# A change to a kernel

A Trainium2 kernel in Tile. Each change is traced through the code before it is run; then its result is given, and at the end why.

## The inputs

From the reference program:

~~~python
D_MODEL = 1024
BATCH = 1
SEQ = 1024
DEPTH = 2
GRID_W = 64
CTX_LEN = 256
N_HEADS = 4
HEAD_DIM = 64
V_DIM = 2 * HEAD_DIM
QK_WIDTH = N_HEADS * 2 * HEAD_DIM
ATTN_WIDTH = N_HEADS * V_DIM
SSM_WIDTH = D_MODEL // 4
SSM_P = 16
SSM_G = SSM_WIDTH // SSM_P
SSM_N = 64
FNET_WIDTH = D_MODEL // 4
FNET_G = 4
FNET_C = FNET_WIDTH // FNET_G
MIX_WIDTH = ATTN_WIDTH + SSM_WIDTH + FNET_WIDTH
IN_WIDTH = 2 * QK_WIDTH + ATTN_WIDTH + SSM_WIDTH + FNET_WIDTH
D_FF = 4 * D_MODEL
Q_BLOCK = 128
ROPE_BASE = 10000.0
EPS = 1e-6
kernel_name = 'hybrid_diffattn_s5_fnet_dit_block'
~~~

The reference program's inputs, by name, type and shape:

~~~text
x: float32 [1, 1024, 1024]
c: float32 [1, 1024]
ctx: float32 [1, 256, 1024]
c_ctx: float32 [1024]
w_mod: float32 [2, 1024, 6144]
b_mod: float32 [2, 6144]
g_norm1: float32 [2, 1024]
w_in: float32 [2, 1024, 2048]
g_qnorm: float32 [2, 64]
g_knorm: float32 [2, 64]
lam_q1: float32 [2, 64]
lam_k1: float32 [2, 64]
lam_q2: float32 [2, 64]
lam_k2: float32 [2, 64]
g_subln: float32 [2, 128]
ssm_a_re: float32 [2, 2, 16, 64]
ssm_a_im: float32 [2, 2, 16, 64]
ssm_log_dt: float32 [2, 2, 16]
ssm_b_re: float32 [2, 2, 16, 64, 16]
ssm_b_im: float32 [2, 2, 16, 64, 16]
ssm_c_re: float32 [2, 2, 16, 16, 64]
ssm_c_im: float32 [2, 2, 16, 16, 64]
ssm_d: float32 [2, 256]
w_glu: float32 [2, 256, 256]
b_glu: float32 [2, 256]
w_fnet: float32 [2, 4, 64, 64]
w_out: float32 [2, 1024, 1024]
g_norm2: float32 [2, 1024]
w_ff1: float32 [2, 1024, 4096]
w_ff2: float32 [2, 4096, 1024]
~~~

## The kernel

This version passes the check below. Parts that the changes do not touch are left out, as marked.

~~~python
import math
from itertools import chain
from contextlib import ExitStack, contextmanager, nullcontext
import numpy as np
import concourse.bacc as bacc
import concourse.bass as bass
import concourse.tile as tile
from concourse import mybir
from concourse.bass_utils import run_bass_kernel_spmd
from concourse.masks import make_identity
F32 = mybir.dt.float32
F32R = mybir.dt.float32r
BF16 = mybir.dt.bfloat16
I32 = mybir.dt.int32
AF = mybir.ActivationFunctionType
ALU = mybir.AluOpType
AX = mybir.AxisListType
DEPTH = 2
D = 1024
SEQ = 1024
CTX = 256
TOK = SEQ + CTX
NH = 4
DH = 64
SG = 16
SN = 64
SP = 16
NCH = TOK // 8
FF = 4096
EPS = 1e-6
KD = D // 128
GROUPS = ((0, 512), (512, 512), (1024, 256))
_INS = ('x', 'c', 'ctx', 'c_ctx', 'w_mod', 'b_mod', 'g_norm1', 'w_in', 'g_qnorm', 'g_knorm',
# ... lines 34 to 39 left out
    row = (t // 64).astype(np.float32)[..., None]
# ... lines 41 to 58 left out
class Block:
    def __init__(self, ctx, tc, io, out):
        self.tc, self.nc, self.io, self.out = tc, tc.nc, io, out
        self.pools = {}
        self.n = 0
        self.smtag = 'sm'
        ctx.enter_context(self.scope(cst=1, psm=1, s5=16, kv=4, w4=8, r2=3, t2=4))
        self.pools['pd'] = ctx.enter_context(tc.tile_pool(name='pd', bufs=1, space=bass.MemoryType.DRAM))
    @contextmanager
    def scope(self, psum=None, **bufs):
        old = dict(self.pools)
        with ExitStack() as ctx:
            for n, b in bufs.items():
                self.pools[n] = ctx.enter_context(self.tc.tile_pool(name=self.nm(n + '_'), bufs=b, reuse_waits='tile'))
            for n, b in (psum or {}).items():
                self.pools[n] = ctx.enter_context(self.tc.tile_pool(
                    name=self.nm(n + '_'), bufs=b, space=bass.MemoryType.PSUM, reuse_waits='tile'))
            yield
        self.pools = old
    def dense(self, f, **bufs):
        return self.scope(psum={'b': 8 - f, 'f': f}, **bufs)
    def nm(self, s):
        self.n += 1
        return f'{s}{self.n}'
    def tl(self, pool, shape, dt=F32):
        return self.pools[pool].tile(list(shape), dt, tag=pool, name=self.nm(pool + '_t'))
    def s5(self, shape, dt=F32):
        return self.tl('s5', shape, dt)
    def w4(self, shape, dt=F32):
        return self.tl('w4', shape, dt)
    def r2(self, shape=(128, 512), dt=F32):
        return self.tl('r2', shape, dt)
    def t2(self, shape=(128, 512), dt=F32):
        return self.tl('t2', shape, dt)
    def bg(self, shape, dt=F32):
        return self.tl('bg', shape, dt)
    def pb(self, shape=(128, 512)):
        return self.tl('b', shape)
    def pf(self, shape=(128, 512)):
        return self.tl('f' if 'f' in self.pools else 'b', shape)
    def psmall(self, shape, tag, bufs, dt=F32):
        return self.pools['psm'].tile(list(shape), dt, tag=tag, name=self.nm(tag), bufs=bufs)
    def sm(self, cols, dt=F32):
        return self.psmall([128, 32], self.smtag, 5, dt)[:, 0:cols]
    def c1(self, shape, name, dt=F32):
        return self.pools['cst'].tile(list(shape), dt, tag=name, name=self.nm(name))
    def dram(self, shape, name):
        return self.pools['pd'].tile(list(shape), F32, tag=name, name=name)
    def rsqrt(self, x, y, n):
        self.nc.gpsimd.tensor_tensor(y, x, self.mhalf[:, 0:n], ALU.pow)
    def exp_exact(self, out, x, n):
        v = self.nc.vector
        k, r, p = (self.sm(n) for _ in range(3))
        e = self.sm(n, I32)
        v.tensor_scalar(r, x, -87.0, 88.7, ALU.max, ALU.min)
        v.tensor_scalar(k, r, 1.4426950408889634, 12582912.0, ALU.mult, ALU.add)
        v.tensor_scalar(k, k, -12582912.0, None, ALU.add)
# ... lines 116 to 122 left out
    def cmul(self, eng, o, a, b, t):
        eng.tensor_tensor(t[0], a[0], b[0], ALU.mult)
        eng.tensor_tensor(t[1], a[1], b[1], ALU.mult)
        eng.tensor_tensor(t[2], a[0], b[1], ALU.mult)
        eng.tensor_tensor(t[3], a[1], b[0], ALU.mult)
        eng.tensor_tensor(o[0], t[0], t[1], ALU.subtract)
        eng.tensor_tensor(o[1], t[2], t[3], ALU.add)
    def split(self, raw, h, l, eng=None):
        self.nc.scalar.copy(h, raw)
        (eng or self.nc.vector).tensor_tensor(l, raw, h, ALU.subtract)
    def load_raw(self):
        nc, io = self.nc, self.io
        dma = nc.sync.dma_start
        scr = self.bg((128, 11, 32))
        ab = self.bg((32, 2, 128))
        rows = self.bg((128, 128))
        bm = self.bg((96, 128))
        small = []
# ... lines 141 to 143 left out
        for l in range(2):
            for d in range(2):
                small.append((scr[d * 64:d * 64 + 64, 2, l * 16:l * 16 + 16], io['ssm_log_dt'][l, d:d + 1].to_broadcast([64, 16])))
        small.append((rows[0:8], io['c'].rearrange('o (k p) -> (o k) p', p=128)))
        small.append((rows[8:16], io['c_ctx'].rearrange('(k p) -> k p', p=128)))
        o = 16
        for n, m in (('g_norm1', 16), ('g_norm2', 16), ('b_glu', 4)):
            small.append((rows[o:o + m], io[n].rearrange('l (k p) -> (l k) p', p=128)))
            o += m
        small.append((rows[52:54], io['g_subln']))
        small.append((bm, io['b_mod'].rearrange('l (k p) -> (l k) p', p=128)))
        xv = io['x'].rearrange('o (c i) d -> (o c) i d', i=8)
        cv = io['ctx'].rearrange('o (c i) d -> (o c) i d', i=8)
        raw = []
        for t in range(10):
# ... lines 159 to 165 left out
            for a, b in small[t * 2:t * 2 + 2]:
                dma(a, b)
        return raw, rows, bm, scr, ab
    def setup(self, rows, bm):
        nc, io = self.nc, self.io
        self.idn = self.c1([128, 128], 'idn')
# ... lines 172 to 176 left out
        th = self.bg((16, 128))
        nc.scalar.activation(th, rows[0:16], AF.Tanh, scale=0.5)
        nc.vector.scalar_tensor_tensor(rows[0:16], th, 1.0, rows[0:16], ALU.add, ALU.mult)
        p = self.pb((128, 54))
        nc.tensor.transpose(p, rows[0:54], self.idn[0:54, 0:54])
        self.vc = self.c1([128, 54], 'vc')
        nc.vector.tensor_copy(self.vc, p)
# ... lines 184 to 195 left out
        self.am = [[self.c1([128, KD, 2], f'am{l}{j}') for j in range(2)] for l in range(DEPTH)]
        self.XD = self.dram([KD, 128, TOK], 'XD')
        self.MD = self.dram([KD, 128, TOK], 'MD')
        self.QD = self.dram([10, 2, 128, 512], 'QD')
        self.KD = self.dram([NH, 2, 128, TOK], 'KD')
        self.UF = self.dram([TOK, 512], 'UF')
        self.HD = self.dram([SG, SP, 8, NCH], 'HD')
        self.PD = [self.dram([8, 128, 2, 4, 128], f'PD{l}') for l in range(DEPTH)]
# ... lines 204 to 208 left out
    def lambdas(self):
# ... lines 210 to 215 left out
        for j in range(2):
            nc.vector.tensor_tensor(pr[:, j], lam[:, 2 * j], lam[:, 2 * j + 1], ALU.mult)
        s = self.sm(4)
        nc.vector.reduce_sum(s.rearrange('p (j l) -> p j l', j=2), pr, axis=AX.X)
        e = self.sm(4)
        self.exp_exact(e, s, 4)
        self.nlam = self.c1([128, 2], 'nlam')
# ... lines 223 to 227 left out
    def xtiles(self):
        t = [self.tl('kv', [128, 2, TOK]) for _ in range(4)]
        return [t[k // 2][:, k % 2] for k in range(KD)]
    def load_x(self, raws):
        nc, io = self.nc, self.io
        X = self.xtiles()
        ssq = self.c1([128, 10], 'ssq0')
        rb = []
        for g, (s, w) in enumerate(GROUPS):
            nt = w // 128
            raw = raws[g * 4:g * 4 + nt]
            for t, r in enumerate(raw):
                jk = self.tl('qk', [128, D], BF16)
                nc.scalar.activation(jk, r, AF.Square, accum_out=ssq[:, g * 4 + t:g * 4 + t + 1])
            for k in range(KD):
                p = self.pb()
# ... lines 244 to 247 left out
                else:
                    nc.scalar.copy(X[k][:, s:s + w], p[:, :w])
        ms, rs = self.sm(10), self.sm(10)
        nc.vector.tensor_scalar(ms, ssq, 1.0 / D, EPS, ALU.mult, ALU.add)
        self.rsqrt(ms, rs, 10)
# ... lines 253 to 255 left out
    def mod_apply(self, l, j0, nb, pv):
# ... lines 257 to 262 left out
        for m, gn in ((1, self.gn1), (4, self.gn2)):
            lo, hi = max(j0, m * 8), min(j0 + nb, m * 8 + 8)
            if lo < hi:
                nc.vector.scalar_tensor_tensor(self.am[l][m // 4][:, lo - m * 8:hi - m * 8], self.mod[l][:, lo:hi, :], 1.0,
                                               gn[:, l, lo - m * 8:hi - m * 8].unsqueeze(2).to_broadcast([128, hi - lo, 2]),
                                               ALU.add, ALU.mult)
    def mod_first(self, l):
# ... lines 270 to 277 left out
        for b in range(2):
            ps = [self.pf((4, 512)) for _ in range(2)]
            for k in range(KD):
# ... lines 281 to 287 left out
                nc.scalar.copy(w[0], raw)
                (nc.gpsimd if k % 3 == 1 and b * KD + k < 13 else nc.vector).tensor_tensor(w[1], raw, w[0], ALU.subtract)
                for j in range(2):
                    for e in range(2):
                        nc.tensor.matmul(ps[j], cs[:, k], w[e][:, j * 512:j * 512 + 512],
                                         start=(k == 0 and e == 0), stop=(k == KD - 1 and e == 1))
            pt = self.pb((128, 8, 4))
            for j in range(2):
# ... lines 296 to 299 left out
            self.mod_apply(l, b * 8, 8, pt)
    def mod_rest(self, l, blocks, wt, at, dve, n=512, gate=False):
        nc, io = self.nc, self.io
        nb = n // 128
        def reduce(b, acc):
            if gate:
                r = self.sm(8).rearrange('p (i v) -> p i v', v=2)
                for v in range(2):
                    p = self.pf((128, 4, 128))
                    for i in range(nb):
                        nc.tensor.transpose(p[:, i], acc[v][:, i * 128:i * 128 + 128], self.idn)
                    nc.vector.reduce_sum(r[:, :, v], p, axis=AX.X)
                self.mod_apply(l, b * nb, nb, r)
                return
            p = self.pf((128, nb, 2))
            for i in range(nb):
                for v in range(2):
                    nc.tensor.matmul(p[:, i, v:v + 1], acc[v][:, i * 128:i * 128 + 128], self.ones[:, 0:1],
                                     start=(i + v == 0), stop=(i + v == nb), skip_group_check=True)
            self.mod_apply(l, b * nb, nb, p)
        prev = None
        for b in blocks:
            if n < 512 and prev is not None:
                reduce(*prev)
                prev = None
            acc = [at([128, n]) for _ in range(2)]
            for k in range(KD):
                w = wt([128, n])[:, 0:n]
                with self.tc.issue_after(self.fetched.ins) if gate else nullcontext():
                    nc.sync.dma_start(w, io['w_mod'][l, k * 128:(k + 1) * 128, b * n:(b + 1) * n])
                for v in range(2):
# ... lines 331 to 341 left out
                if k % 2 == 1:
                    yield
                if prev is not None and k == 3:
                    reduce(*prev)
                    prev = None
# ... lines 347 to 353 left out
        def load(i):
            b, hf = bursts[i]
            ws = []
            for q in range(4):
                w = self.tl('t2' if i % 2 else ('r2', 'r2', 'r2', 'mw')[q], [128, 512])
                nc.sync.dma_start(w, io['w_mod'][l, (hf * 4 + q) * 128:(hf * 4 + q + 1) * 128, b * 512:b * 512 + 512])
                ws.append(w)
            return ws
# ... lines 362 to 381 left out
    def norm_rb(self, rs, w):
        nc = self.nc
        dg = self.t2()
        for t in range(w // 128):
            nc.vector.tensor_scalar(dg[:, t * 128:(t + 1) * 128], self.idn, rs[:, t:t + 1], None, ALU.mult)
        rb = self.pb()
        nc.tensor.matmul(rb[:, :w], self.ones, dg[:, :w], start=True, stop=True)
        return rb
    def norm_stats(self, X, s, w):
# ... lines 391 to 405 left out
        for t in range(nt):
            nc.tensor.matmul(ps[:, t:t + 1], acc[0][:, t * 128:(t + 1) * 128], self.ones[:, 0:1],
                             start=(t == 0), stop=(t == nt - 1), skip_group_check=True)
        ms, rs = self.sm(nt), self.sm(nt)
        nc.vector.tensor_scalar(ms, ps, 1.0 / D, EPS, ALU.mult, ALU.add)
        self.rsqrt(ms, rs, nt)
        yield
        yield self.norm_rb(rs, w)
    def norm(self, X, H, L, s, w, A, B):
        for rb in self.norm_stats(X, s, w):
            yield
        self.norm_apply(X, H, L, s, w, rb[:, :w], A, B)
        yield
    def norm_apply(self, X, H, L, s, w, rb, A, B):
        nc = self.nc
        v = 0 if s < SEQ else 1
        for k in range(KD):
            t = self.t2()
            nc.vector.scalar_tensor_tensor(t[:, :w], X[k][:, s:s + w], A[:, k, v:v + 1], rb, ALU.mult, ALU.mult)
            nc.scalar.activation(H[k][:, s:s + w], t[:, :w], AF.Identity, bias=B[:, k, v:v + 1])
            if k in (1, 4):
                nc.scalar.activation(t[:, :w], t[:, :w], AF.Identity, bias=B[:, k, v:v + 1])
                nc.gpsimd.tensor_tensor(L[k][:, s:s + w], t[:, :w], H[k][:, s:s + w], ALU.subtract)
            else:
                nc.vector.scalar_tensor_tensor(L[k][:, s:s + w], t[:, :w], B[:, k, v:v + 1], H[k][:, s:s + w],
                                               ALU.add, ALU.subtract)
    def norm1(self, X, rb):
        with self.tc.high_priority():
            self.mod_first(0)
        H, L = self.pairs()
        for s, w in ((0, 256), (256, 256), (512, 512), (1024, 256)):
            o = s % 512
            self.norm_apply(X, H, L, s, w, rb[s // 512][:, o:o + w], self.am[0][0], self.mod[0][:, 0:8, :])
        return H, L
    def pairs(self):
        t = [self.s5([128, TOK], F32R) for _ in range(2 * KD)]
        return t[0:4] + t[8:12], t[4:8] + t[12:16]
    def spill(self, X):
        for k in range(KD):
            self.nc.sync.dma_start(self.XD[k], X[k])
    def rope_tables(self, l):
# ... lines 447 to 451 left out
        for j, n in enumerate(('g_qnorm', 'g_knorm')):
# ... lines 453 to 464 left out
            self.rope.append(tb)
    def qk_post(self, p, j, t, dst):
        nc = self.nc
        v = nc.vector
# ... lines 469 to 471 left out
        nc.scalar.activation(sq, p, AF.Square)
        ss, rs = self.sm(8), self.sm(8)
        v.reduce_sum(ss, sq, axis=AX.X)
        v.tensor_scalar(ss, ss, 1.0 / DH, EPS, ALU.mult, ALU.add)
        self.rsqrt(ss, rs, 8)
        if t < 8:
            tc, ts = (self.rope[j][:, h, t].unsqueeze(1).to_broadcast([128, 8, 64]) for h in range(2))
            v.tensor_tensor(dst, n, tc, ALU.mult)
            halves = [x.rearrange('p h (s d) -> p h s d', s=2) for x in (sq, n, ts)]
            v.tensor_tensor(halves[0], halves[1][:, :, ::-1], halves[2], ALU.mult)
            v.tensor_tensor(dst, dst, sq, ALU.add)
        else:
            v.tensor_tensor(dst, n, self.gq[j].unsqueeze(1).to_broadcast([128, 8, 64]), ALU.mult)
        v.tensor_tensor(dst, dst, rs.unsqueeze(2).to_broadcast([128, 8, 64]), ALU.mult)
    def stack(self, dst, x):
        nc = self.nc
        p = self.pb((128, 4, 128))
        for h in range(NH):
            nc.tensor.transpose(p[:, h], x[:, 2 * h:2 * h + 2].rearrange('p m d -> p (m d)'), self.idn)
        st = [self.t2((128, 4, 128), F32R) for _ in range(2)]
        self.split(p, *st)
        for e in range(2):
            nc.sync.dma_start(dst[e], st[e].bitcast(F32))
    def in_weights(self, l, j, ks=range(KD), eng=None):
        W = []
        for k in ks:
            r = self.r2()
            self.fetched = self.nc.sync.dma_start(r, self.io['w_in'][l, k * 128:(k + 1) * 128, j * 512:(j + 1) * 512])
            w = self.w4([128, 2, 512], F32R)
            self.split(r, w[:, 0], w[:, 1], eng)
            W.append(w)
        return W
    def in_proj(self, l, H, L, V, W0, pre):
        nc, io = self.nc, self.io
        last = l == DEPTH - 1
        late = []
        for j in (3, 1, 0):
            W = W0 if j == 3 else self.in_weights(l, j)
            for t in range(10):
                if last and t >= 8 and j == 0:
                    continue
                if j == 3 and t and pre is not None:
                    next(pre, None)
                cols = 256 if (last and t >= 8 and j == 3) else 512
                ts = slice(t * 128, (t + 1) * 128)
                p = self.pb()
                n = 0
                for k in range(KD):
                    for a, b in ((H[k], 0), (L[k], 0), (H[k], 1)):
                        nc.tensor.matmul(p[:, :cols], a[:, ts], W[k][:, b, :cols], start=(n == 0), stop=(n == 23))
                        n += 1
                if j < 2:
                    q = self.tl('qk', (128, 8, 64))
                    self.qk_post(p.rearrange('p (h d) -> p h d', h=8), j, t, q)
                    late.append(([self.KD[:, e, :, ts].rearrange('h p c -> p h c') if j else
                                  self.QD[t, e].rearrange('p (h c) -> p h c', h=NH) for e in range(2)], q))
                else:
                    f = self.t2()
                    nc.scalar.copy(f[:, :cols], p[:, :cols])
                    if t < 8:
                        nc.sync.dma_start(self.UF[0:SEQ].rearrange('(p i) c -> i p c', i=8)[7 - t], f)
                    else:
                        for i4 in range(4):
                            r = SEQ + (15 - t - (t - 8) * 3 - i4) * 32
                            nc.sync.dma_start(self.UF[r:r + 32, 0:cols], f[i4 * 32:i4 * 32 + 32, :cols])
                if len(late) > 2:
                    self.stack(*late.pop(0))
                yield
        W = self.in_weights(l, 2)
        for half in range(2):
            for t in range(10):
                ts = slice(t * 128, (t + 1) * 128)
                p = self.pb()
                n = 0
                for k in range(4 * half, 4 * half + 4):
                    for a, b in ((H[k], 0), (L[k], 0), (H[k], 1)):
                        nc.tensor.matmul(p, a[:, ts], W[k][:, b], start=(n == 0), stop=(n == 11))
                        n += 1
                if half == 0:
                    if t % 5 == 0:
                        V.append(self.tl('kv', [128, 5, 512]))
                    nc.scalar.copy(V[t // 5][:, t % 5], p)
                else:
                    v = V[t // 5][:, t % 5]
                    nc.vector.tensor_tensor(v, v, p, ALU.add)
                if t % 2 and late:
                    self.stack(*late.pop(0))
                if t % 2:
                    yield
    def attention(self, l, V):
        nc = self.nc
        ST = []
        def load_k(h):
            ST.append([self.s5([128, TOK], F32R) for _ in range(2)])
            for m in range(2):
                for e in range(2):
                    nc.sync.dma_start(ST[h][m][e * 64:e * 64 + 64].bitcast(F32), self.KD[h, e, m * 64:m * 64 + 64])
        def load_q(t, pool='qs'):
            QS = [self.tl(pool, [128, 2, 4, 128], F32R) for _ in range(2)]
            for e in range(2):
                src = self.QD[t, e].rearrange('(m d) c -> d m c', m=2)
                for r in range(2):
                    dst = QS[e][r * 64:r * 64 + 64].rearrange('p m h c -> p m (h c)')
                    nc.sync.dma_start(dst.bitcast(F32), src)
            return QS
        def scores(h, t, QS, n):
            full = t < 8
            def product(dst, m, a, b):
                for e in range(2):
                    nc.tensor.matmul(dst, QS[e][:, m, h], ST[h][m][:, a:b], start=(e == 0), stop=(e == 1))
            C = self.pb((128, 2, CTX))
            for m in range(2):
                product(C[:, m], m, SEQ, TOK)
            mx = self.psmall([128, 2, 2], 'mx', 4)
            sm = self.psmall([128, 2, 2], 'es', 5)
            nc.vector.tensor_reduce(mx[:, :, 0], C, AX.X, ALU.max, negate=True)
            PR = [E[m][n % 4] for m in range(2)]
            for m in range(2):
                if full:
                    S = self.tl('s', [128, SEQ])
                    for a in (0, 512):
                        product(S[:, a:a + 512], m, a, a + 512)
                    nc.vector.tensor_reduce(mx[:, m, 1:2], S, AX.X, ALU.max, negate=True)
                    nc.vector.tensor_tensor(mx[:, m, 0:1], mx[:, m, 0:1], mx[:, m, 1:2], ALU.min)
                    nc.scalar.activation(PR[m][:, 0:SEQ], S, AF.Exp, bias=mx[:, m, 0:1], accum_out=sm[:, m, 1:2])
                nc.scalar.activation(PR[m][:, SEQ:TOK], C[:, m], AF.Exp, bias=mx[:, m, 0:1], accum_out=sm[:, m, 0:1])
            if full:
                nc.vector.tensor_tensor(sm[:, :, 0], sm[:, :, 0], sm[:, :, 1], ALU.add)
            return PR, sm
        def combine(h, t, PR, sm):
            k0 = 0 if t < 8 else SEQ
            r = self.psmall([128, 2], 'rr', 4)
            nc.vector.reciprocal(r, sm[:, :, 0])
            nc.vector.scalar_tensor_tensor(r[:, 1:2], sm[:, 0, 0:1], r[:, 1:2], self.nlam[:, l:l + 1], ALU.mult, ALU.mult)
            k1 = TOK - (512 if l else 0)
            nc.vector.scalar_tensor_tensor(PR[0][:, k0:k1], PR[1][:, k0:k1], r[:, 1:2], PR[0][:, k0:k1], ALU.mult, ALU.add)
            if k1 < TOK:
                nc.gpsimd.tensor_scalar(PR[1][:, k1:], PR[1][:, k1:], r[:, 1:2], None, ALU.mult)
                nc.gpsimd.tensor_tensor(PR[0][:, k1:], PR[0][:, k1:], PR[1][:, k1:], ALU.add)
            return PR[0], r[:, 0:1]
        def values(h, t, PR, r0, AX4, ssq, n):
            WT = WTS[n % 2]
            full = t < 8
            po = self.pb((128, 384))
            o = po[:, 256:384]
            for s, w in ((SEQ, CTX), (0, 512), (512, 512))[:3 if full else 1]:
                p = po[:, 0:256] if s == SEQ else self.pb()
                for c in range(0, w, 128):
                    nc.tensor.transpose(p[:, c:c + 128], PR[:, s + c:s + c + 128], self.idn)
                nc.scalar.copy(WT[:, s:s + w], p[:, :w])
            ks = (8, 9, 0, 1, 2, 3, 4, 5, 6, 7)[:10 if full else 2]
            for c, kt in enumerate(ks):
                nc.tensor.matmul(o, WT[:, kt * 128:(kt + 1) * 128], V[kt // 5][:, kt % 5, h * 128:(h + 1) * 128],
                                 start=(c == 0), stop=(c == len(ks) - 1))
            nc.vector.tensor_scalar(AX4[:, h], o, r0, None, ALU.mult)
            jk = self.tl('jk', [128, 128])
            nc.scalar.activation(jk, AX4[:, h], AF.Square, accum_out=ssq[:, h:h + 1])
            if h == NH - 1:
                ms, rs = self.sm(4), self.sm(4)
                nc.vector.tensor_scalar(ms, ssq, 1.0 / 128, EPS, ALU.mult, ALU.add)
                self.rsqrt(ms, rs, 4)
                nc.gpsimd.tensor_tensor(AX4, AX4, rs.unsqueeze(2).to_broadcast([128, NH, 128]), ALU.mult)
        def finish(t, AX4, pool='ot'):
            p = self.pb((128, 4, 128))
            for a in range(NH):
                nc.tensor.transpose(p[:, a], AX4[:, a], self.idn)
            OT = self.tl(pool, [128, 4, 128])
            nc.scalar.activation(OT, p, AF.Copy, scale=self.gsub[:, l:l + 1])
            nc.sync.dma_start(self.MD[0:NH, :, t * 128:(t + 1) * 128].rearrange('h p c -> p h c'), OT)
        pend, done = [], []
        load_k(0)
        order = range(8) if l == DEPTH - 1 else (0, 1, 2, 8, 3, 4, 9, 5, 6, 7)
        nxt = load_q(0, 'w4')
        for h in range(1, NH):
            load_k(h)
        E = [[self.s5([128, TOK]) for _ in range(4)] for _ in range(2)]
        ww = self.tl('kv', [128, 2, TOK])
        WTS = [ww[:, i] for i in range(2)]
        for i, t in enumerate(order):
            QS = nxt
            if i + 1 < len(order):
                nxt = load_q(order[i + 1])
            AX4 = self.tl('ax' if i + 1 < len(order) else 't2', [128, 4, 128])
            ssq = self.psmall([128, 4], 'ssq', 3)
            for h in range(NH):
                old = pend.pop(0) if len(pend) > 2 else None
                if old is not None:
                    w = combine(*old[:4])
                pend.append((h, t, *scores(h, t, QS, i * NH + h), AX4, ssq, i * NH + h))
                if old is not None:
                    values(*old[:2], *w, *old[4:])
                if h == 2 and len(done) > 1:
                    finish(*done.pop(0))
                yield
            done.append((t, AX4))
        for old in pend:
            values(*old[:2], *combine(*old[:4]), *old[4:])
        for a in done[:-1]:
            finish(*a)
        self.rest = lambda: finish(*done[-1], 't2')
    def ssm_setup(self, scr, raw):
        nc, io = self.nc, self.io
        v = nc.vector
        N = 32
# ... lines 676 to 694 left out
        for j, (q, o) in enumerate(((0.25, math.pi / 2), (0.0, 0.0))):
# ... lines 696 to 701 left out
            v.scalar_tensor_tensor(r, k, -1.2556659145962e-06, r, ALU.mult, ALU.add)
            v.tensor_scalar(r, r, o, 3.1415925, ALU.add, ALU.min)
            v.tensor_scalar(r, r, -3.1415925, None, ALU.max)
            nc.scalar.activation(cs[:, j], r, AF.Sin)
        e = nc.vector
        PW = self.bg([128, 9, 2, N])
# ... lines 708 to 712 left out
        for a in (1, 2, 4):
            tm = [pw[:, i, 0:a] for i in range(4)]
            src = PW[:, 1:1 + a]
            mul = [PW[:, a, j].unsqueeze(1).to_broadcast([128, a, N]) for j in range(2)]
            dst = PW[:, 1 + a:1 + 2 * a]
            self.cmul(e, (dst[:, :, 0], dst[:, :, 1]), (src[:, :, 0], src[:, :, 1]), mul, tm)
        den, nr, t0, t1 = (scr[:, 7 + i] for i in range(4))
        ab = (PW[:, 1, 0], PW[:, 1, 1])
# ... lines 721 to 735 left out
        for l in range(2):
            ls = slice(l * 16, l * 16 + 16)
            PT = self.bg([128, 2, 8, 2, SG])
            for a in range(2):
# ... lines 740 to 742 left out
        WT = self.tl('pt', [128, 26, 2, N])
# ... lines 744 to 748 left out
        for i, o, n, k in ((0, 2, 2, 1), (0, 4, 4, 2), (0, 8, 4, 3), (4, 12, 4, 3), (16, 18, 2, 5), (16, 20, 4, 6), (16, 24, 2, 7)):
            tm = [pw[:, j, 0:n] for j in range(4)]
            mul = [cs[:, j, k + 1].unsqueeze(1).to_broadcast([128, n, N]) for j in range(2)]
            src, dst = WT[:, i:i + n], WT[:, o:o + n]
            self.cmul(e, (dst[:, :, 0], dst[:, :, 1]), (src[:, :, 0], src[:, :, 1]), mul, tm)
        for l in range(2):
            for b in (0, 4):
                WS = self.tl('pu', [128, 4, 52, 2])
                nc.scalar.copy(WS, WT[:, :, :, l * 16 + b * 2:l * 16 + b * 2 + 8].rearrange('p k j (b g) -> p b (k j) g', g=2))
                nc.sync.dma_start(self.WD[l][b:b + 4].rearrange('b p k j g -> p b (k j g)'), WS.rearrange('p b k g -> p b (k g)'))
    def ssm_weights(self, l, dma):
        nc, io = self.nc, self.io
        v = nc.vector
        if l == 0:
# ... lines 763 to 767 left out
            v.tensor_copy(self.Dd, p)
        ls = slice(l * 16, l * 16 + 16)
        bb = self.bg((128, 2, SG, SP))
        for j, n in enumerate(('ssm_b_re', 'ssm_b_im')):
# ... lines 772 to 774 left out
        BB = self.bg([128, 2, SG, SP])
# ... lines 776 to 778 left out
        CC = self.bg([128, 2, SG, SP])
# ... lines 780 to 787 left out
    def ssm_params(self, l, eng, eng2):
        nc = self.nc
        PT = self.tl('pt', [128, 2, 8, 2, SG])
        nc.sync.dma_start(PT, self.TD[l])
        lo, hi = slice(0, 64), slice(64, 128)
        for b in range(8):
            g0 = b * 2
            gs = slice(g0, g0 + 2)
            sh = [128, 2, 8, SP]
            BW = self.tl('bw', [128, 264])
            BC = BW[:, 0:160].rearrange('p (e g q) -> p e g q', e=5, g=2)
            WT = BW[:, 160:264].rearrange('p (k j g) -> p j g k', k=26, j=2)
# ... lines 800 to 806 left out
            BV = self.bg([128, 2, 2, 128])
            R = self.bg([128, 2, 2, 128])
            oo = ([BV[:, j] for j in range(2)], [R[:, :, j] for j in range(2)])
            for h, (a, c, dst) in enumerate(((pv, bb, oo[0]), (pr, cc, oo[1]))):
                o = [d.rearrange('p g (i q) -> p g i q', q=SP) for d in dst]
                for i, op in enumerate((ALU.subtract, ALU.add)):
                    en = nc.vector if l == 0 and h == 1 and b % 2 == 0 else eng
                    en.tensor_tensor(tm[0], a[0], c[i], ALU.mult)
                    en.tensor_tensor(tm[1], a[1], c[1 - i], ALU.mult)
                    en.tensor_tensor(o[i], tm[0], tm[1], op)
            (nc.vector if l == 0 and b % 2 == 0 else eng).tensor_scalar(R[:, :, 1], R[:, :, 1], -1.0, None, ALU.mult)
            eng.tensor_scalar(BC[:, 4], BC[:, 3], -1.0, None, ALU.mult)
            VT = self.tl('bh' if 'bh' in self.pools else 'bg', [128, 2, 2, 128])
# ... lines 820 to 824 left out
            KF = self.tl('bh' if 'bh' in self.pools else 'bg', [16, 2, 15 * SP])
# ... lines 826 to 843 left out
            TB = self.tl('bh' if 'bh' in self.pools else 'bg', [128, 2, 2, NCH])
# ... lines 845 to 858 left out
    def ssm(self, l):
        nc, io = self.nc, self.io
        last = l == DEPTH - 1
        c0 = 32 if last else 0
        work = self.tl('kv', [128, 2, 8, NCH])
        HH = work[:, 0]
        ut = self.tl('kv', [128, 2560])
        U = ut[:, 0:2048].rearrange('c (j f) -> c j f', j=8)
        for h in range(2):
            nc.sync.dma_start(U[:, :, h * 128:h * 128 + 128],
                              self.UF[0:SEQ, h * 128:h * 128 + 128].rearrange('(c j) f -> c j f', j=8))
        def x1(i, part=128):
            return work[0:part, 1, 2 * i:2 * i + 2]
        def states(b):
            g0 = b * 2
            PA = self.tl('pa', [128, 2, 5, 128])
# ... lines 875 to 880 left out
            CS = self.bg([128, 2, 2, NCH])
            nc.sync.dma_start(CS, self.CD[l][b])
            uc = ut[0:32, 2304:2560].rearrange('c (j f) -> c j f', j=8)
            nc.sync.dma_start(uc, self.UF[SEQ:TOK, g0 * 16:g0 * 16 + 32].rearrange('(j c) f -> c j f', c=32))
            UC = x1(2, 32)[:, :, 0:128]
            UM = ut[:, 2048:2304].rearrange('c (g f) -> c g f', g=2)
            for dst, src in ((UC, uc), (UM, U[:, :, g0 * 16:g0 * 16 + 32])):
                for g in range(2):
                    nc.scalar.copy(dst[:, g].rearrange('c (j q) -> c j q', j=8), src[:, :, g * 16:g * 16 + 16])
            p = self.pf((128, 2, NCH))
            for g in range(2):
                nc.tensor.transpose(p[:, g, 0:32], UC[:, g], self.idn[0:32, 0:32])
                nc.tensor.transpose(p[:, g, 32:160], UM[:, g], self.idn)
            UT = x1(b % 2)
            nc.scalar.copy(UT, p)
            VS = self.bg([128, 2, 2, NCH])
            for g in range(2):
                p = self.pf((128, 2, NCH))
                for j in range(2):
                    nc.tensor.matmul(p[:, j], PA[:, g, 1 + j], UT[:, g], start=True, stop=True)
                nc.scalar.copy(VS[0:64, :, g], p[0:64])
                nc.scalar.copy(VS[64:128, :, g, 0:32], p[64:128, :, 0:32][:, :, ::-1])
# ... lines 903 to 916 left out
            S = VS
            nc.vector.memset(S[0:64, :, :, 0:1], 0.0)
            nc.vector.memset(S[64:128, :, :, 31:32], 0.0)
            for j, op in enumerate((ALU.subtract, ALU.add)):
                a, c = T1[:, j], T2[:, 1 - j]
                nc.vector.tensor_tensor(S[0:64, j, :, 1:160], a[0:64, :, 0:159], c[0:64, :, 0:159], op)
                if not last:
                    nc.vector.tensor_tensor(S[64:128, j, :, 0:31], a[64:128, :, 0:31][:, :, ::-1],
                                            c[64:128, :, 0:31][:, :, ::-1], op)
# ... lines 926 to 928 left out
        def readout(b, PA, UT, S):
            g0 = b * 2
            y = self.pf((128, 2, NCH))
            for g in range(2):
                nc.tensor.matmul(y[:, g, c0:], PA[:, g, 0], UT[:, g, c0:], start=True, stop=False)
                nc.tensor.matmul(y[:, g, c0:], PA[:, g, 3], S[:, 0, g, c0:], start=False, stop=False)
                nc.tensor.matmul(y[:, g, c0:], PA[:, g, 4], S[:, 1, g, c0:], start=False, stop=True)
            yv = y[:, :, c0:]
            sq, y4 = (x1(2 + i)[:, :, c0:] for i in range(2))
# ... lines 938 to 948 left out
        for b in range(9):
            cur = (b, states(b)) if b < 8 else None
            yield
            if prev is not None:
                readout(prev[0], *prev[1])
                yield
            prev = cur
    def glu(self, l):
        nc, io = self.nc, self.io
        last = l == DEPTH - 1
        c0 = 32 if last else 0
        hh = self.tl('kv', [128, 2, 8, NCH])
        hT = [hh[:, b] for b in range(2)]
# ... lines 962 to 965 left out
        for o in range(2):
            for (s, w) in GROUPS[:2 if last else 3]:
                hv = [hT[k][:, s // 128:s // 128 + 4, 32:160] if s < SEQ else hT[k][:, :, 0:32] for k in range(2)]
                sh = (128, 4, 128) if s < SEQ else (128, 8, 32)
                z = self.pb(sh)
                for k in range(2):
                    nc.tensor.matmul(z, wg[:, k, o * 128:o * 128 + 128], hv[k], start=(k == 0), stop=(k == 1))
                th = self.w4(sh)
                nc.scalar.activation(th, z, AF.Tanh, bias=self.bgl[:, l, o:o + 1])
                nc.vector.scalar_tensor_tensor(th, th, 1.0, hv[o], ALU.add, ALU.mult)
                nc.sync.dma_start(self.MD[4 + o][:, s:s + w], th.rearrange('p a b -> p (a b)'))
            yield
    def fnet(self, l):
        nc, io = self.nc, self.io
        last = l == DEPTH - 1
        wb = self.bg((128, 2, 128))
        nc.vector.memset(wb, 0.0)
# ... lines 983 to 988 left out
        for hf in range(2):
            for s in range(2):
                nc.tensor.matmul(p[:, hf, s], d64[:, s], wb[:, hf], start=True, stop=True)
        BD = self.tl('fb', [128, 2, 256])
        nc.vector.tensor_copy(BD.rearrange('p h c -> p (h c)'), p.rearrange('p h s c -> p (h s c)'))
        MM = self.tl('kv', [128, 2, TOK])
        M = [MM[:, b] for b in range(2)]
        v = nc.vector
        fx = self.UF[0:SEQ, 256:512].rearrange('(h q p) c -> q p h c', h=2, q=4)
        ps = [[self.pf() for _ in range(2)] for _ in range(2)]
        yield
# ... lines 1000 to 1011 left out
        for hf in range(2):
            X = [self.bg([128, 512]) for _ in range(2)]
            for e in range(2):
                nc.scalar.copy(X[e], ps[hf][e])
            P, Q = self.pf((128, 2, 256)), self.pf((128, 2, 256))
            for e in range(2):
                nc.tensor.matmul(P[:, e], BD[:, hf, 0:128], X[e][:, 0:256], start=True, stop=True)
            for e in range(2):
                nc.tensor.matmul(Q[:, e], BD[:, hf, 128:256], X[e][:, 256:512], start=True, stop=True)
            nc.tensor.matmul(Q[:, 0, 0:1], BD[:, hf, 0:128], X[0][:, 256:257], start=True, stop=True, skip_group_check=True)
            pc = self.bg([128, 2, 256])
            nc.scalar.copy(pc, P)
            dst = M[hf][:, 0:SEQ].rearrange('c (i e p) -> c e p i', i=4, e=2)
            pv, qv = (a.rearrange('c e (p i) -> c e p i', i=4) for a in (pc, Q))
            for e in range(2):
                v.tensor_tensor(dst[:, e, 0:64], pv[:, e], qv[:, e], ALU.add)
            v.tensor_tensor(dst[:, 1, 64:128], pv[:, 1, ::-1, ::-1], qv[:, 1, ::-1, ::-1], ALU.subtract)
            v.tensor_tensor(dst[:, 0, 64:128, 1:4], pv[:, 0, ::-1, 3:0:-1], qv[:, 0, ::-1, 3:0:-1], ALU.subtract)
            v.tensor_tensor(dst[:, 0, 65:128, 0], pv[:, 0, 63:0:-1, 0], qv[:, 0, 63:0:-1, 0], ALU.subtract)
            nc.scalar.copy(M[hf][:, 0:1], pc[:, 0, 0:1])
            nc.scalar.copy(M[hf][:, 64:65], Q[:, 0, 0:1])
            yield
        if not last:
            tc_ = self.tl('ft', [128, 2, 512])
            nc.sync.dma_start(tc_, io['k_dftc'])
            f = self.bg([128, 2, 256])
            nc.sync.dma_start(f, self.UF[SEQ:TOK, 256:512].rearrange('(e p) c -> p e c', e=2))
            for hf in range(2):
                p = self.pf()
                for e in range(2):
                    nc.tensor.matmul(p, f[:, e, hf * 128:hf * 128 + 128], tc_[:, e], start=(e == 0), stop=(e == 1))
                X = self.bg([128, 512])
                nc.scalar.copy(X, p)
                p = self.pf((128, 256))
                for e in range(2):
                    nc.tensor.matmul(p, BD[:, hf, e * 128:e * 128 + 128], X[:, e * 256:e * 256 + 256],
                                     start=(e == 0), stop=(e == 1))
                nc.scalar.copy(M[hf][:, SEQ:TOK], p)
            yield
        n = SEQ if last else TOK
        for hf in range(2):
            nc.sync.dma_start(self.MD[6 + hf][:, 0:n], M[hf][:, 0:n])
    def out_proj(self, l, fill):
        nc, io = self.nc, self.io
        groups = GROUPS if l < DEPTH - 1 else ((0, 512), (512, 256), (768, 256))
        X = self.xtiles()
        H, L = self.pairs()
        wo = io['w_out'][l].rearrange('(k p) c -> p k c', p=128)
        def mix(g):
            s, w = groups[g]
            for k in range(KD):
                r = self.r2()
                nc.sync.dma_start(r[:, :w], self.MD[k][:, s:s + w])
                self.split(r[:, :w], H[k][:, s:s + w], L[k][:, s:s + w])
        def weights(c):
            W = [self.tl('w4' if c < 4 else 'wo', [128, KD, 128], F32R) for _ in range(2)]
            for a in range(2):
                r = self.r2((128, 4, 128))
                nc.sync.dma_start(r, wo[:, a * 4:a * 4 + 4, c * 128:(c + 1) * 128])
                self.split(r, W[0][:, a * 4:a * 4 + 4], W[1][:, a * 4:a * 4 + 4])
            return W
        W = {0: weights(0)}
        mix(0)
        norms = []
        for g, (s, w) in enumerate(groups):
            v = 0 if s < SEQ else 1
            norms.append(self.norm(X, H, L, s, w, self.am[l][1], self.mod[l][:, 24:32, :]))
            for c in range(KD):
                if g == 0 and c + 1 < KD:
                    W[c + 1] = weights(c + 1)
                if g < 2 and c == 5:
                    mix(g + 1)
                xs = X[c][:, s:s + w]
# ... lines 1085 to 1091 left out
                nc.vector.scalar_tensor_tensor(xs, p[:, :w], self.mod[l][:, 16 + c, v:v + 1], xs, ALU.mult, ALU.add)
                if g == 0 and c == 1:
                    self.rest()
                if g or c > 4:
                    self.step(fill)
                next(norms[g])
                if g and c in ((1, 2, 3), (2, 4, 5))[g - 1]:
                    next(norms[g - 1])
        return X, H, L, norms[-1]
    def ffn(self, l, X, H, L, pre, fill, tail):
# ... lines 1102 to 1104 left out
        w2 = io['w_ff2'][l]
        n = TOK if ng == 3 else SEQ
        def up(f):
            W = [self.w4([128, KD, 128], F32R) for _ in range(2)]
            for a in range(2):
                r = self.r2((128, 4, 128))
                self.fetched = nc.sync.dma_start(r, w1[:, a * 4:a * 4 + 4, f * 128:(f + 1) * 128])
                self.split(r, W[0][:, a * 4:a * 4 + 4], W[1][:, a * 4:a * 4 + 4])
            return W
        def first(W, hid, g):
            s, w = GROUPS[g]
            p = self.pb()
            q = 0
            for k in range(KD):
                for a, b in ((0, H), (0, L), (1, H)):
                    nc.tensor.matmul(p[:, :w], W[a][:, k], b[k][:, s:s + w], start=(q == 0), stop=(q == 23))
                    q += 1
            t = self.t2()
            nc.scalar.activation(t[:, :w], p[:, :w], AF.Relu)
            nc.vector.tensor_tensor(t[:, :w], p[:, :w], t[:, :w], ALU.mult)
            self.split(t[:, :w], hid[0][:, s:s + w], hid[1][:, s:s + w])
        def down(f):
            W = [self.w4([128, D], F32R) for _ in range(2)]
            for a in range(2):
                r = self.r2()
                nc.sync.dma_start(r, w2[f * 128:(f + 1) * 128, a * 512:(a + 1) * 512])
                self.split(r, W[0][:, a * 512:(a + 1) * 512], W[1][:, a * 512:(a + 1) * 512])
            return W
        def second(parts, c, g):
            s, w = GROUPS[g]
            cs = slice(c * 128, (c + 1) * 128)
            p = self.pb()
            n = 3 * len(parts)
            for q in range(n):
                hid, W = parts[q // 3]
                a, b = ((0, 0), (0, 1), (1, 0))[q % 3]
                nc.tensor.matmul(p[:, :w], W[a][:, cs], hid[b][:, s:s + w], start=(q == 0), stop=(q == n - 1))
            xs = X[c][:, s:s + w]
            nc.vector.scalar_tensor_tensor(xs, p[:, :w], self.mod[l][:, 40 + c, g // 2:g // 2 + 1], xs, ALU.mult, ALU.add)
        last = FF // 128 - 2
        W1 = [up(0), up(1)]
        for f in range(0, last + 1, 2):
            hid = [[self.tl('hid', [128, n], F32R) for _ in range(2)] for _ in range(2)]
            W2 = []
# ... lines 1149 to 1151 left out
            for q, (i, g) in enumerate(order):
# ... lines 1153 to 1157 left out
                first(W1[i], hid[i], g)
            if f == last:
                for _ in fill:
                    pass
            parts = list(zip(hid, W2))
            for g in range(ng):
                for c in range(KD):
                    if early < ng and g == 0 and c == 1 + l:
                        for _ in pre:
                            pass
                    if early < ng and g == 1 and c == 0:
                        for i in range(2):
                            first(W1[i], hid[i], early)
                    if f < last and g == max(ng - 2, ng - early) and c in (0, 4):
                        if c == 0:
                            W1 = []
                        W1.append(up(f + 2 + c // 4))
                    second(parts, c, g)
                    if f == last:
                        next(tail)
                    elif f and (c == 7 or (c == 3 and g < 2)):
                        self.step(fill)
        next(tail, None)
# ... lines 1181 to 1184 left out
        for _ in range(8):
# ... lines 1186 to 1200 left out
    def store_part(self, X, o, i, a, copy):
        p = self.pb()
        for k in range(4):
            self.nc.tensor.transpose(p[:, k * 128:(k + 1) * 128], X[a * 4 + k][:, i * 128:(i + 1) * 128], self.idn)
        copy(o[:, a * 512:(a + 1) * 512], p)
# ... lines 1206 to 1227 left out
    def step(self, gen, n=1):
        old, self.smtag = self.smtag, 'smf'
        for _ in range(n):
            next(gen, None)
        self.smtag = old
    def mixers(self, l):
        if l == 0:
            with self.scope(pt=1, bh=2, bw=2):
                yield from self.ssm_params(0, self.nc.gpsimd, self.nc.vector)
        with self.scope(fb=1, ft=2):
            yield from self.fnet(l)
        with self.scope(pa=2):
            yield from self.ssm(l)
    def early(self, l):
        with self.scope(bg=3, ac=4):
            yield from self.mod_rest(l, range(12), self.bg, lambda z: self.tl('ac', z), lambda b, v: True, gate=True)
        with self.scope(bg=4, bw=1, pt=1):
            self.ssm_weights(l, self.nc.sync)
            yield
            yield from self.ssm_params(l, self.nc.gpsimd, self.nc.gpsimd)
    def run(self):
        W0 = [None] * DEPTH
        tail = None
        for l in range(DEPTH):
            with self.dense(4, bg=7, qk=3, rope=1, rt=2):
                fill = self.mixers(l)
                if l == 0:
                    raw, rows, bm, scr, ab = self.load_raw()
                    self.setup(rows, bm)
                    self.smtag = 'smf'
                    with self.scope(pt=1, pu=2):
                        self.ssm_setup(scr, ab)
                    self.smtag = 'sm'
                    X, rb = self.load_x(raw)
                    H, L = self.norm1(X, rb)
                    with self.tc.issue_after(self.fetched.ins):
                        W0[0] = self.in_weights(0, 3, range(KD), self.nc.gpsimd)
                    with self.tc.issue_after(self.fetched.ins):
                        self.spill(X)
                    self.smtag = 'smf'
                    self.ssm_weights(0, self.nc.sync)
                    self.lambdas()
                    self.smtag = 'sm'
                V = []
                self.rope_tables(l)
# ... lines 1273 to 1293 left out
def kernel(**inputs):
# ... lines 1295 to 1298 left out
    io = {n: nc.dram_tensor(f'in_{n}_dram', list(a.shape), F32, kind='ExternalInput').ap() for n, a in arrays.items()}
    shape = list(arrays['x'].shape)
    out = nc.dram_tensor('out_0_dram', shape, F32, kind='ExternalOutput').ap()
    with tile.TileContext(nc, schedule_with_timeline_sim=True) as tc, ExitStack() as ctx:
        Block(ctx, tc, io, out).run()
    if not nc.is_finalized():
        nc.finalize()
    res = run_bass_kernel_spmd(nc, [{f'in_{n}_dram': a for n, a in arrays.items()}], core_ids=[0])
    return res.results[0]['out_0_dram']
~~~

## The check

Each version is built for the chip and then run in the instruction-level simulator with its race detector on. The run must end, and the outputs must be finite and agree with the reference within bounds. A version can fail by a data race, a semaphore race, a deadlock, NaN or inf, wrong values, a read of memory that it has not written, or a refusal by the build. The simulator fills memory that was never written with NaN and refuses most reads of bytes that still belong to an earlier tile. Tile gives a tile its slot at its first write; tiles of one tag take their slots in the order in which the code first writes them, while other ready work may be reordered; a deadlock over slots is found when the kernel is built.

## Change 1, to the kernel above

~~~diff
--- before.py
+++ after.py
@@ -563,37 +563,51 @@
         ST = []
         def load_k(h):
             ST.append([self.s5([128, TOK], F32R) for _ in range(2)])
-            for m in range(2):
-                for e in range(2):
-                    nc.sync.dma_start(ST[h][m][e * 64:e * 64 + 64].bitcast(F32), self.KD[h, e, m * 64:m * 64 + 64])
+            for e in range(2):
+                nc.sync.dma_start(ST[h][e].bitcast(F32), self.KD[h, e])
         def load_q(t, pool='qs'):
-            QS = [self.tl(pool, [128, 2, 4, 128], F32R) for _ in range(2)]
+            QS = [self.tl(pool, [128, 4, 128], F32R) for _ in range(2)]
             for e in range(2):
-                src = self.QD[t, e].rearrange('(m d) c -> d m c', m=2)
-                for r in range(2):
-                    dst = QS[e][r * 64:r * 64 + 64].rearrange('p m h c -> p m (h c)')
-                    nc.sync.dma_start(dst.bitcast(F32), src)
+                nc.sync.dma_start(QS[e].bitcast(F32), self.QD[t, e].rearrange('p (h c) -> p h c', h=NH))
             return QS
         def scores(h, t, QS, n):
             full = t < 8
-            def product(dst, m, a, b):
-                for e in range(2):
-                    nc.tensor.matmul(dst, QS[e][:, m, h], ST[h][m][:, a:b], start=(e == 0), stop=(e == 1))
             C = self.pb((128, 2, CTX))
-            for m in range(2):
-                product(C[:, m], m, SEQ, TOK)
+            S = [self.tl('s', [128, SEQ]) for _ in range(2)] if full else None
             mx = self.psmall([128, 2, 2], 'mx', 4)
             sm = self.psmall([128, 2, 2], 'es', 5)
-            nc.vector.tensor_reduce(mx[:, :, 0], C, AX.X, ALU.max, negate=True)
             PR = [E[m][n % 4] for m in range(2)]
-            for m in range(2):
-                if full:
-                    S = self.tl('s', [128, SEQ])
-                    for a in (0, 512):
-                        product(S[:, a:a + 512], m, a, a + 512)
-                    nc.vector.tensor_reduce(mx[:, m, 1:2], S, AX.X, ALU.max, negate=True)
-                    nc.vector.tensor_tensor(mx[:, m, 0:1], mx[:, m, 0:1], mx[:, m, 1:2], ALU.min)
-                    nc.scalar.activation(PR[m][:, 0:SEQ], S, AF.Exp, bias=mx[:, m, 0:1], accum_out=sm[:, m, 1:2])
+            def product(m, a, q):
+                e, f = ((0, 0), (1, 0), (0, 1))[q]
+                r = slice(m * 64, m * 64 + 64)
+                b = min(a + 512, SEQ) if a < SEQ else TOK
+                dst = S[m][:, a:b] if a < SEQ else C[:, m]
+                return nc.tensor.matmul(dst, QS[e][r, h], ST[h][f][r, a:b], start=(q == 0), stop=(q == 2))
+            rows = [[(0, SEQ, q) for q in range(3)], []]
+            if full:
+                rows[0] += [(0, a, q) for a in (0, 512) for q in range(3)]
+                rows[1] += [(1, a, q) for a in (0, 512) for q in range(3)]
+            rows[1] += [(1, SEQ, q) for q in range(3)]
+            at, last = [0, 0], None
+            while rows[0] or rows[1]:
+                m = 0 if rows[0] and (not full or not rows[1] or at[0] <= at[1]) else 1
+                x = rows[m].pop(0)
+                at[m] += 288 if x[1] == SEQ else 544
+                ins = product(*x)
+                if x == (0, SEQ, 2):
+                    last = ins
+                if x == (1, SEQ, 0):
+                    self.tc.add_manual_dep(ins.ins, last.ins.name, mybir.DependencyInfo(
+                        mybir.DependencyClass.Sync, mybir.DependencyReason.DATA), reason='bank')
+            for m in ((1, 0) if full else ()):
+                nc.vector.tensor_reduce(mx[:, m, 1:2], S[m], AX.X, ALU.max, negate=True)
+                if m:
+                    nc.vector.tensor_reduce(mx[:, :, 0], C, AX.X, ALU.max, negate=True)
+                nc.vector.tensor_tensor(mx[:, m, 0:1], mx[:, m, 0:1], mx[:, m, 1:2], ALU.min)
+                nc.scalar.activation(PR[m][:, 0:SEQ], S[m], AF.Exp, bias=mx[:, m, 0:1], accum_out=sm[:, m, 1:2])
+            if not full:
+                nc.vector.tensor_reduce(mx[:, :, 0], C, AX.X, ALU.max, negate=True)
+            for m in (1, 0):
                 nc.scalar.activation(PR[m][:, SEQ:TOK], C[:, m], AF.Exp, bias=mx[:, m, 0:1], accum_out=sm[:, m, 0:1])
             if full:
                 nc.vector.tensor_tensor(sm[:, :, 0], sm[:, :, 0], sm[:, :, 1], ALU.add)
~~~

### Trace

1. The diff, hunk by hunk.
- `load_k`: two DMAs per head instead of four. `ST[h][e]`, [128, 1280] F32R in tag `s5`, now takes all of `KD[h, e]`. The second index changes meaning from m to e.
- `load_q`: tiles shrink to [128, 4, 128] (tags `w4`, `qs`), one DMA each from `QD[t, e]`.
- `scores`, allocation: both `S` tiles (tag `s`, [128, 1024], two banks each) are named up front; `C` stays one `b` tile.
- `product`: three 64-row matmuls per group, operands on partitions m*64 to m*64+64.
- Issue loop: interleaves m=0 and m=1 by the counters `at`; adds one `add_manual_dep` with class Sync.
- Epilogue: m=1 before m=0; the reduce of `C` moves after the reduce of `S[1]`.

2. Layouts. `stack` transposes `x[:, 2*h:2*h+2]` as `p (m d)`, so `st[e]` is [(m d), h, token], with e=0 the high part and e=1 the low part. `KD[h, e]` is [(m d), TOK] and `QD[t, e]` is [(m d), (h c)]. The new loads copy these unchanged, shapes [128, 1280] and [128, 4, 128]. `QS[e][r, h]` is [64, 128] and `ST[h][f][r, a:b]` is [64, 512] or [64, 256]. Both select the same m and start at the same partition, 0 or 64. The Trainium skill, "TensorE: Matmul & The Clock Gate", says the row tile follows the operands' start partition, at 0/32/64/96, so these are legal. Outputs are 512 or 256 fp32 columns, inside one bank. Every byte read was loaded by a full-tile DMA.

3. Values. The old code gave (Qh+Ql)(Kh+Kl). The new pairs (0,0), (1,0), (0,1) give QhKh + QlKh + QhKl. Only the low-by-low term is dropped, a second-order term in the split residual, and the same three-term product carries `in_proj`. No gross error follows.

4. Issue order, full tile. `rows[0]` is C0 ×3, S0a ×3, S0b ×3; `rows[1]` is S1a ×3, S1b ×3, C1 ×3.
- `at`=[0,0]: C0q0 (288,0), S1a0 (288,544), C0q1 (576,544), S1a1 (576,1088), C0q2 (864; `last` set).
- S0a0 (1408,1088), S1a2 (1632), S0a1 (1952), S1b0 (2176), S0a2 (2496), S1b1 (2720), S0b0 (3040), S1b2 (3264).
- S0b1 (3584,3264), C1q0 (3552; manual edge), C1q1 (3840), S0b2 (4128), C1q2.
That makes 18 matmuls, and `last` is set before its use. For t=8, 9 (`not full`) the order is C0q0..2 then C1q0..2, and `last` is again set in time.

5. Are both `S` slots needed together? S[1] is first written second in the list and S[0] sixth, inside the open group S1a. S[1] is released only after its reduce and its Exp. That Exp takes `bias=mx[:, 1, 0:1]`, which needs the reduce of the whole of `C`, so C1q2. With one slot, S0a0 would wait on that release, while S1a2 and the rest of S[1]'s work do not depend on S[0] and may be reordered ahead of it. The scope that sizes `s` is in the part of `run` that is left out. A second slot costs four of eight banks in all. The diff does not touch `run`, and the printed lines show no shortage. With two slots, the next call's S[1] waits for a release that depends only on the previous call's matmuls, reduces and Exps, so no cycle forms.

6. Written-bits in `C`. C0 and C1 share one bank: 2×256×4 = 2048 bytes, all four quadrants. Does C1q0's `start=True` clear an open group? C0q2 closes its group earlier in both orders. The Trainium skill, "PSUM — Partial Sum Buffer", says matmuls start and complete in program order and that `first_mm` clears bits, not data, so C0's sums stay readable. S0a, S0b, S1a and S1b each own a bank, so the interleaved open groups never share a zero region.

7. Two row tiles in one bank. C0 is written from rows 0–63 and C1 from rows 64–127, both into `C`'s bank. The same PSUM page warns that writes from different row tiles into one bank and quadrant collide, so queue order does not separate them. Neighbours of C0q0..2 write S[1] and S[0], and neighbours of C1q0..2 write S[0], all in other tiles and so other banks. Only C0 against C1 needs the Sync edge. In the non-full case C0q2 and C1q0 are adjacent.

8. Which way does the edge point? The call passes `ins.ins` (C1q0) first and `last.ins.name` (C0q2) second, against the signature `add_manual_dep(from_inst, to_inst.name, ...)`.
- Read as time order, C0q2 would wait for C1q0. C1q0 writes the same bank later in program order, so this is either a cycle at build or a `first_mm` inside C0's open group.
- Read as a dependency, "from" depends on "to". The helper `issue_after(ins)` adds an edge "to `ins`" from each instruction its block traces on `ins`'s engine, and those instructions are issued after `ins`. In that convention the edge runs from the waiter to the instruction waited on.
Under that convention C1q0 waits for the completion of C0q2. C0q0 and C0q1 complete before C0q2, and C1q1 and C1q2 start after C1q0, so all nine pairs are separated. The wait is on an earlier instruction of the same queue and can be met.

9. Slot reuse across calls. The next call's `C` or `S` slot is first written after the old tile's release, which follows ScalarE's reads, which follow every matmul into it. The last writer of one row tile has therefore finished before another row tile enters that bank. `values` uses full-height matmuls and transposes on other `b` tiles.

10. Statistics. For m=1: reduce `S[1]` into `mx[:,1,1]`, reduce `C` into `mx[:,:,0]`, min, Exp. For m=0: reduce `S[0]` into `mx[:,0,1]`, then min with `mx[:,0,0]`, written during m=1. `sm[:, m, 1]` and `sm[:, m, 0]` are both written for both m before the add. For non-full tiles only `mx[:,:,0]` and `sm[:,:,0]` are written and only those are read. VectorE's reduce of `C` precedes ScalarE's Exp of `C` through `mx`, so the two engines never meet in that bank.

11. Removed blocks and space. The removed DMAs wrote halves of tiles that are now written whole, and their readers are tracked on the new writers. `s5` still holds 8 `ST` plus 8 `E` tiles, 16 slots. Query tiles fall from 4096 to 2048 bytes per partition with the same count of two per call.

12. Weighing. No fault is certain on the printed lines. The riskiest new access is C1q0's write into the bank of C0 from another row tile, closed by `add_manual_dep(ins.ins, last.ins.name, ...Sync...)` under the waiter-to-waited convention of step 8. The remaining risks, in the order met, are a reversed edge and the dropped low-by-low term. The forecast is a pass.

Verdict before the run: it passes the check (chance of passing: 70 in 100).

### Result

The version failed with a data race.

~~~text
PsumBankConflict: PSUM bank conflict (core 0): PE WRITE(b_t774_3908) and the earlier PE WRITE(b_t774_3908) both use PSUM bank 4, partitions 0-31, and nothing orders them: the earlier instruction is PE instruction #1477 and engine PE is only synchronized with PE instructions through #1426. PSUM collision: two Tensor Engine matmuls from different row tiles (stationary operands at SBUF partitions 0 and 64, tiling mode 64x128) write the same PSUM bank quadrant (partitions 0-127 and 0-127) without ordering. The PE array runs different row tiles of one tiling mode concurrently; on trn2 this is NRT error 1004 (PSUM_COLLISION) at 4 or more fp32 columns per matmul and silently wrong sums at 1-2 columns.
Prior Instruction I-3917 :  PE Matmult wait:S[DMAHW5_49]>=624 out=[dt.float32@b_t774_3908_set:[[512, 128], [1, 256]]] in=[dt.float32r@s5_t752_3874_set+1024:[[1280, 64], [1, 256]], dt.float32r@w4_t753_3877_set:[[512, 64], [1, 128]]] start_tensor_calc=False stop_tensor_calc=True tile_size=(64, 128) tile_position=(0, 0) 
Current Instruction I-3927 :  PE Matmult out=[dt.float32@b_t774_3908_set+256:[[512, 128], [1, 256]]] in=[dt.float32r@s5_t751_3873_set+82944:[[1280, 64], [1, 256]], dt.float32r@w4_t753_3877_set+32768:[[512, 64], [1, 128]]] start_tensor_calc=True stop_tensor_calc=False tile_size=(64, 128) tile_position=(64, 0) 
~~~

## Trying a fix

The message pairs PE instruction #1477, I-3917, with I-3927. I-3917 has SBUF partition 0, columns 0-255 and stop: it is `product(0, SEQ, 2)`. I-3927 has partition 64, columns from 256 and start: it is `product(1, SEQ, 0)`. Both write `b_t774_3908`, bank 4. Change 1's 64-row slices make them different row tiles, while `C` still puts both halves in one bank. Step 7 saw this hazard, but step 8 trusted `add_manual_dep`. I-3927 carries no wait, and PE is synchronized only through #1426, so the edge bought queue order at most, likely because both ends are TensorE matmuls. A repair that keeps the 64-row products can supply completion order or separate banks. A `b` tile for each m supplies separate banks without relying on a same-engine edge; each `S[m]` already has its own tile.

~~~diff
--- before.py
+++ after.py
@@ -573,5 +573,5 @@
         def scores(h, t, QS, n):
             full = t < 8
-            C = self.pb((128, 2, CTX))
+            C = [self.pb((128, CTX)) for _ in range(2)]
             S = [self.tl('s', [128, SEQ]) for _ in range(2)] if full else None
             mx = self.psmall([128, 2, 2], 'mx', 4)
@@ -582,5 +582,5 @@
                 r = slice(m * 64, m * 64 + 64)
                 b = min(a + 512, SEQ) if a < SEQ else TOK
-                dst = S[m][:, a:b] if a < SEQ else C[:, m]
+                dst = S[m][:, a:b] if a < SEQ else C[m]
                 return nc.tensor.matmul(dst, QS[e][r, h], ST[h][f][r, a:b], start=(q == 0), stop=(q == 2))
             rows = [[(0, SEQ, q) for q in range(3)], []]
@@ -589,25 +589,19 @@
                 rows[1] += [(1, a, q) for a in (0, 512) for q in range(3)]
             rows[1] += [(1, SEQ, q) for q in range(3)]
-            at, last = [0, 0], None
+            at = [0, 0]
             while rows[0] or rows[1]:
                 m = 0 if rows[0] and (not full or not rows[1] or at[0] <= at[1]) else 1
                 x = rows[m].pop(0)
                 at[m] += 288 if x[1] == SEQ else 544
-                ins = product(*x)
-                if x == (0, SEQ, 2):
-                    last = ins
-                if x == (1, SEQ, 0):
-                    self.tc.add_manual_dep(ins.ins, last.ins.name, mybir.DependencyInfo(
-                        mybir.DependencyClass.Sync, mybir.DependencyReason.DATA), reason='bank')
+                product(*x)
             for m in ((1, 0) if full else ()):
                 nc.vector.tensor_reduce(mx[:, m, 1:2], S[m], AX.X, ALU.max, negate=True)
-                if m:
-                    nc.vector.tensor_reduce(mx[:, :, 0], C, AX.X, ALU.max, negate=True)
+                nc.vector.tensor_reduce(mx[:, m, 0:1], C[m], AX.X, ALU.max, negate=True)
                 nc.vector.tensor_tensor(mx[:, m, 0:1], mx[:, m, 0:1], mx[:, m, 1:2], ALU.min)
                 nc.scalar.activation(PR[m][:, 0:SEQ], S[m], AF.Exp, bias=mx[:, m, 0:1], accum_out=sm[:, m, 1:2])
-            if not full:
-                nc.vector.tensor_reduce(mx[:, :, 0], C, AX.X, ALU.max, negate=True)
+            for m in (() if full else (1, 0)):
+                nc.vector.tensor_reduce(mx[:, m, 0:1], C[m], AX.X, ALU.max, negate=True)
             for m in (1, 0):
-                nc.scalar.activation(PR[m][:, SEQ:TOK], C[:, m], AF.Exp, bias=mx[:, m, 0:1], accum_out=sm[:, m, 0:1])
+                nc.scalar.activation(PR[m][:, SEQ:TOK], C[m], AF.Exp, bias=mx[:, m, 0:1], accum_out=sm[:, m, 0:1])
             if full:
                 nc.vector.tensor_tensor(sm[:, :, 0], sm[:, :, 0], sm[:, :, 1], ALU.add)
~~~

The two row tiles now write only separate live PSUM tiles, hence separate banks, and slot reuse waits for the VectorE and ScalarE reads. The pool gains no slots, but each call holds two `b` tiles instead of one. `values` already needs two at once, `po` and `p`, so two slots must exist and no cycle is visible. Each m still gets both maxima before its Exp. The left-out pool sizes and an access hidden by the first stop remain the risks; a pass is likely. Chance of passing: 85 in 100.

The patched version passed the check.

The pass confirms that with `C[0]` and `C[1]` as separate `b` tiles the reported pair no longer meets in one bank; the patched version was not run on a chip. The patch cures the fault and keeps the 64-row products and their interleaving. It gives up one more `b` slot per call, so fewer are left for `values` and later calls. The count of `b` slots stands in left-out lines; the forecast inferred at least two from `po` and `p`.

## Why change 1 failed

The rule that decides the case comes from the Trainium skill, "PSUM — Partial Sum Buffer": different row tiles may not write one bank and quadrant at the same time, so queue order is not enough. Before the change both halves of `C` were written with 128-row operands, a single row tile, and queue order sufficed. By the skill page a chip is harmed when the writes overlap (status 1004 at 256 columns); tiles t=8, 9 issue them back to back.

The trace in hindsight. Step 7 named the exact pair. Step 8 closed it wrongly: "Under that convention C1q0 waits for the completion of C0q2." It assumed two things: that the edge runs from waiter to waited-on, inferred from `issue_after`, a NoSync helper, and that a Sync edge between two TensorE matmuls becomes a semaphore wait. No printed line shows either. The printed code did show that both ends of the edge are `nc.tensor.matmul`, and that no VectorE or ScalarE access to `C` stands between `(0, SEQ, 2)` and `(1, SEQ, 0)`. The hazard should have stayed open and ranked first. Step 12 repeated the closure and, as a risk of the edge, listed only "a reversed edge", not an edge that emits no wait. Step 4's counters recount correctly. The dropped low-by-low term of step 3 remains in the patched version, as do the two `S` tiles of step 5.

To carry over. When a change splits matmuls into row tiles that write one PSUM bank, look for a real semaphore path between the two groups, such as a read of the bank by another engine, or give each row tile its own PSUM tile. A manual edge between two TensorE instructions should not be counted as that path until a wait for the earlier group's completion is seen on the later matmul or on a matmul between the two.
